# A change to a kernel

A Trainium2 kernel in Tile. Each change is traced through the code before it is run; then its result is given, and at the end why.

## The inputs

From the reference program:

~~~python
D_MODEL = 1024
BATCH = 1
SEQ = 256
DEPTH = 2
CHUNK = 64
Q_BLOCK = 128
EPS = 1e-6
ROPE_BASE = 10000.0
RET_HEADS = 4
RET_DK = 128
RET_DV = 256
RET_QK = RET_HEADS * RET_DK
RET_V = RET_HEADS * RET_DV
LRU_WIDTH = D_MODEL
LRU_BLOCKS = 8
LRU_BW = LRU_WIDTH // LRU_BLOCKS
CONV_W = 4
LRU_C = 8.0
FOX_HEADS = 8
FOX_DH = 128
FOX_W = FOX_HEADS * FOX_DH
D_FF = 4 * D_MODEL
N_BRANCH = 3
SPLITS = (RET_QK, RET_QK, RET_V, RET_V, LRU_WIDTH, LRU_WIDTH, FOX_W, FOX_W, FOX_W, FOX_HEADS, N_BRANCH * D_MODEL)
D_IN = 2 * RET_QK + 2 * RET_V + 2 * LRU_WIDTH + 3 * FOX_W + FOX_HEADS + N_BRANCH * D_MODEL
kernel_name = 'chunk_causal_hybrid_retention_rglru_fox_block'
_drawn_inputs = setup_inputs
def setup_inputs(seed: int = 0) -> dict:
    key = jax.random.key(seed)
    ks = jax.random.split(key, 28)
    f32 = jnp.float32
    L, D = DEPTH, D_MODEL
    def nrm(k, shape, scale):
        return jax.random.normal(k, shape, f32) * scale
    a0 = jax.random.uniform(ks[14], (L, LRU_WIDTH), f32, 0.9, 0.999)
    s = a0 ** (1.0 / LRU_C)
    lam = jnp.log(s) - jnp.log1p(-s)
    return {
        'x': nrm(ks[0], (BATCH, SEQ, D), 1.0),
        'c': nrm(ks[1], (BATCH, D), 1.0),
        'ada_w': nrm(ks[2], (L, D, 6 * D), D ** -0.5),
        'ada_b': nrm(ks[3], (L, 6 * D), 0.02),
        'norm_pre_mix': 1.0 + nrm(ks[4], (L, D), 0.05),
        'norm_post_mix': 1.0 + nrm(ks[5], (L, D), 0.05),
        'norm_pre_mlp': 1.0 + nrm(ks[6], (L, D), 0.05),
        'norm_post_mlp': 1.0 + nrm(ks[7], (L, D), 0.05),
        'w_in': nrm(ks[8], (L, D, D_IN), D ** -0.5),
        'conv_w': nrm(ks[9], (L, CONV_W, LRU_WIDTH), CONV_W ** -0.5),
        'conv_b': nrm(ks[10], (L, LRU_WIDTH), 0.02),
        'lru_w_a': nrm(ks[11], (L, LRU_BLOCKS, LRU_BW, LRU_BW), LRU_BW ** -0.5),
        'lru_b_a': nrm(ks[12], (L, LRU_WIDTH), 0.02),
        'lru_w_x': nrm(ks[13], (L, LRU_BLOCKS, LRU_BW, LRU_BW), LRU_BW ** -0.5),
        'lru_b_x': nrm(ks[15], (L, LRU_WIDTH), 0.02),
        'lru_lambda': lam,
        'fox_b_f': jax.random.uniform(ks[16], (L, FOX_HEADS), f32, 1.0, 5.0),
        'ret_w_o': nrm(ks[17], (L, RET_V, D), RET_V ** -0.5),
        'lru_w_o': nrm(ks[18], (L, LRU_WIDTH, D), LRU_WIDTH ** -0.5),
        'fox_w_o': nrm(ks[19], (L, FOX_W, D), FOX_W ** -0.5),
        'w_out': nrm(ks[20], (L, D, D), D ** -0.5),
        'mlp_w1': nrm(ks[21], (L, D, D_FF), D ** -0.5),
        'mlp_w2': nrm(ks[22], (L, D_FF, D), D_FF ** -0.5),
    }
def setup_inputs(seed=0):
    import zlib
    import numpy as np
    out = dict(_drawn_inputs(seed))
    spreads = {}
    factors = {'conv_b': 3.109, 'lru_b_a': 34.473, 'lru_b_x': 8.0}
    for name, (base, spread) in spreads.items():
        noise = np.random.default_rng([zlib.crc32(name.encode()), seed]).standard_normal(out[name].shape)
        drawn = base * np.exp(spread * noise) if base else spread * noise
        out[name] = jnp.asarray(drawn.astype(out[name].dtype))
    for name, factor in factors.items():
        out[name] = (out[name] * factor).astype(out[name].dtype)
    return out
~~~

## The kernel

This version passes the check below.

~~~python
import math
from contextlib import ExitStack
import numpy as np
import concourse.bass as bass
import concourse.tile as tile
from concourse import mybir
from concourse._compat import with_exitstack
F32 = mybir.dt.float32
F32R = mybir.dt.float32r
I32 = mybir.dt.int32
BF16 = mybir.dt.bfloat16
AF = mybir.ActivationFunctionType
ALU = mybir.AluOpType
PSUM = bass.MemoryType.PSUM
KH = 4
NRAW = 5
NHL = 4
PL = None
ROW_SLOTS = {('rv', 0): (PL, PL), ('qk', 0): (PL, PL), ('rv', 1): ('T1', 'T2'), ('qk', 1): ('T3', 'T4'),
             ('rv', 2): (PL, PL), ('qk', 2): (PL, PL), ('rv', 3): ('T8', 'T10'), ('qk', 3): ('T5', 'T9')}
SLOTS = {('lru', 0): ('T3', 'T4'),
         ('rv', 0): ('T2', PL), ('rv', 1): (PL, PL), ('rv', 2): (PL, 'T6'), ('rv', 3): ('T9', 'T10'),
         ('w_o', 0): ('T5', 'T6'), ('w_o', 3): ('T8', 'T9'),
         ('w1', 0): ('T10', PL), ('w1', 1): (PL, PL), ('w1', 2): (PL, 'T6'), ('w1', 3): ('T5', 'T8'),
         ('w2', 14): ('T6', 'T9'), ('w2', 15): ('T10', 'T1')}
TRN = 3
TRF = (0, 3)
PIN = True
DEEP = ('w1', 'w2', 'w_f')
SPARE_SLOTS = (PL, PL, PL, PL, 'T6', 'T9', 'T10')
P = 128
D = 1024
KD = D // P
S = 256
L = 2
FF = 4 * D
NH_R = 4
NH_F = 8
C = 256
EPS = 1e-6
QSCALE = 128 ** -0.5
GELU_C = math.sqrt(2.0 / math.pi)
PARTS = {'sh_m': 0, 'sc_m': 1, 'gt_m': 2, 'sh_f': 3, 'sc_f': 4, 'gt_f': 5}
W_IN = {'rq': (0, 512), 'rk': (512, 512), 'rv': (1024, 1024), 'rg': (2048, 1024), 'lx': (3072, 1024),
        'ly': (4096, 1024), 'fq': (5120, 1024), 'fk': (6144, 1024), 'fv': (7168, 1024),
        'g0': (8200, 1024), 'g1': (9224, 1024), 'g2': (10248, 1024)}
FF_OFF = 8192
VEC = {}
_o = 0
for _n, _w in (('ada_b', 48), ('pre_mix', 8), ('post_mix', 8), ('pre_mlp', 8), ('post_mlp', 8), ('conv_w', 32),
               ('conv_b', 8), ('b_a', 8), ('b_x', 8), ('lam', 8), ('b_f', 8)):
    VEC[_n] = (_o, _w)
    _o += _w
NVEC = _o
CON = {}
_o = 0
for _n, _w in (('ident', 128), ('cos', 256), ('sin', 256), ('dec', NH_R * 256), ('mask', 256), ('tri', 256)):
    CON[_n] = (_o, _w)
    _o += _w
NCON = _o
def mix_order(l):
    first = 'g0 g0 g0 lx g0 lx g1 lx g1 lx lru' if l == 0 else \
            'rv rv rv rv rq rk g0 rq rk g0 lx g0 lx g0 lx g1 lx lru g1'
    rest = 'rg rg rg rg g1 w_r w_r w_r w_r g1 ly ly ly ly fq w_l w_l w_l w_l fv fv fv fv fq fq fq fk fk fk fk g2 g2 g2 ' \
           'g2 w_f w_f w_f w_f w_o w_o w_o w_o'
    order = first.split() + rest.split()
    return [(n, order[:i].count(n)) for i, n in enumerate(order)]
def mlp_order():
    w1 = lambda g: [('w1', 4 * g + c) for c in range(4)]
    w2 = lambda g: [('w2', 4 * g + c) for c in range(4)]
    return w1(0) + w1(1) + w2(0) + w1(2) + w2(1) + w1(3) + w2(2) + w2(3)
def wide(name, cix):
    return name in ('rv', 'w_o', 'w2') or (name == 'w1' and cix < 4)
def weight_order():
    order = [o for c in range(4) for o in (('ada', 0, 'sc_m', c), ('ada', 0, 'sh_m', c), ('rows', 0, 'rv', c),
                                           ('rows', 0, 'qk', c))]
    def spread(l, gem, ada, lo, hi):
        at = [lo + (hi - lo) * i // max(len(ada), 1) for i in range(len(ada))]
        for i, (n, c) in enumerate(gem):
            order.append(('gemm', l, n, c))
            while at and at[0] <= i:
                at.pop(0)
                order.append(ada.pop(0))
        assert not ada
    for l in range(L):
        n = len(mix_order(l))
        spread(l, mix_order(l), [('ada', l, p, c) for p in ('gt_m', 'sc_f', 'sh_f') for c in range(4)], n - 25, n - 8)
        parts = [(l, 'gt_f')] + ([(l + 1, 'sc_m'), (l + 1, 'sh_m')] if l + 1 < L else [])
        spread(l, mlp_order(), [('ada',) + p + (c,) for p in parts for c in range(4)], 5, 25)
    return order
ORDER = weight_order()
@with_exitstack
def trunk_kernel(ctx, tc, x, c, vec, con, ffw, wts, out):
    nc = tc.nc
    cpool = ctx.enter_context(tc.tile_pool(name="cpool", bufs=1))
    wp = ctx.enter_context(tc.tile_pool(name="wp", bufs=2))
    up = ctx.enter_context(tc.tile_pool(name="up", bufs=1))
    tp = ctx.enter_context(tc.tile_pool(name="tp", bufs=2))
    sp = ctx.enter_context(tc.tile_pool(name="sp", bufs=2))
    pg = ctx.enter_context(tc.tile_pool(name="pg", bufs=2, space=PSUM))
    pa = ctx.enter_context(tc.tile_pool(name="pa", bufs=4, space=PSUM))
    dp = ctx.enter_context(tc.tile_pool(name="dp", bufs=2, space=bass.MemoryType.DRAM))
    pz = ctx.enter_context(tc.tile_pool(name="pz", bufs=2, space=PSUM))
    V, A, T = nc.vector, nc.scalar, nc.tensor
    csb = cpool.tile([P, NCON], F32, name="csb")
    vsb = cpool.tile([P, L, NVEC], F32, name="vsb")
    sir = cpool.tile([P, D], F32, name="sir")
    xs = cpool.tile([P, 2, D], F32, name="xs")
    ccol = sp.tile([P, KD], F32, name="ccol")
    nc.sync.dma_start(ccol, c)
    nc.sync.dma_start(csb[:, :P], con[:, :P])
    for t in range(2):
        nc.sync.dma_start(xs[:, t, :], x[t])
    nc.sync.dma_start(vsb, vec)
    def cn(name):
        o, w = CON[name]
        return csb[:, o:o + w]
    def vc(l, name):
        o, w = VEC[name]
        return vsb[:, l, o:o + w]
    ident = cn('ident')
    ones = cpool.tile([P, P], F32, name="ones")
    V.memset(ones, 1.0)
    col1 = cpool.tile([P, 1], F32, name="col1")
    V.memset(col1, 1.0)
    mhalf = cpool.tile([P, 8], F32, name="mhalf")
    V.memset(mhalf, -0.5)
    lf = cpool.tile([P, 2, P], F32, name="lf")
    V.memset(lf, 0.0)
    NPT = 2
    pth = [cpool.tile([P, 512], F32R, name=f"pth{i}") for i in range(NPT)]
    ptl = [cpool.tile([P, 512], F32R, name=f"ptl{i}") for i in range(NPT)]
    sel = cpool.tile([P, NH_F, P], F32R, name="sel")
    def log1p(e, n):
        d = sp.tile([P, 16], F32, name="lp_d", tag="lp_d")[:, :n]
        z = sp.tile([P, 16], F32, name="lp_z", tag="lp_z")[:, :n]
        w = sp.tile([P, 16], F32, name="lp_w", tag="lp_w")[:, :n]
        p = sp.tile([P, 16], F32, name="lp_p", tag="lp_p")[:, :n]
        V.tensor_scalar(d, e, 2.0, None, ALU.add)
        V.reciprocal(d, d)
        V.tensor_tensor(z, e, d, ALU.mult)
        V.tensor_tensor(w, z, z, ALU.mult)
        V.tensor_scalar(p, w, 1.0 / 15, None, ALU.mult)
        for k in (13, 11, 9, 7, 5, 3):
            V.scalar_tensor_tensor(p, p, 1.0 / k, w, ALU.add, ALU.mult)
        V.scalar_tensor_tensor(p, p, 1.0, z, ALU.add, ALU.mult)
        return p
    def rstd(total, n, scale, eng=nc.gpsimd):
        v = sp.tile([P, 8], F32, name="rs_v", tag="rs_v")[:, :n]
        r = sp.tile([P, 8], F32, name="rs_r", tag="rs_r", bufs=4)[:, :n]
        eng.tensor_scalar(v, total, scale, EPS, ALU.mult, ALU.add)
        nc.gpsimd.tensor_tensor(r, v, mhalf[:, :n], ALU.pow)
        return r
    def sumsq(ms, sq, first, last):
        nc.gpsimd.tensor_tensor(sq[:, 0, :], sq[:, 0, :], sq[:, 1, :], ALU.add)
        for j in range(2):
            T.matmul(ms[:, j:j + 1], sq[:, 0, j * P:(j + 1) * P], col1, start=(first and j == 0),
                     stop=(last and j == 1), skip_group_check=True)
    pos = [0]
    def raw_half(i, extra=None):
        n = C if extra is None else C + NH_F
        t = wp.tile([P, KH, n], F32, name="wraw", tag="wraw", bufs=NRAW)
        src = wts[pos[0], i]
        if extra is None:
            nc.sync.dma_start(t.rearrange("p k c -> p (k c)"), src)
        else:
            nc.sync.dma_start(t[:, :, :C], src.rearrange("p (k c) -> p k c", k=KH))
            nc.sync.dma_start(t[:, :, C:], extra[:, i * KH:(i + 1) * KH, :])
        return t
    spare = [0]
    def load_split(l, name, cix, rows=False, between=None):
        parts = []
        for i in range(2):
            t = raw_half(i, ffw[l] if (name, cix) == ('fv', 0) else None)
            n = t.shape[-1]
            if rows:
                own = ROW_SLOTS[name, cix][i]
            elif (name, cix) in SLOTS:
                own = SLOTS[name, cix][i]
            elif name in ('w1', 'w2') and (name, cix) < ('w2', 12):
                own = SPARE_SLOTS[spare[0] % len(SPARE_SLOTS)]
                spare[0] += 1
            else:
                own = PL
            if own:
                both = U(own, [P, 2, KH, C], F32R, "wown")
                hi, lo = both[:, 0], both[:, 1]
            else:
                hi = wp.tile([P, KH, n], F32R, name="whi", tag="whi", bufs=NHL)
                lo = wp.tile([P, KH, n], F32R, name="wlo", tag="wlo", bufs=NHL)
            A.copy(hi, t)
            if between and i == 0:
                between()
            V.tensor_tensor(lo, t, hi.bitcast(F32), ALU.subtract)
            parts.append((hi, lo))
        pos[0] += 1
        if rows:
            return [[p.rearrange("p (k j) c -> p k (j c)", k=2) for p in hl] for hl in parts]
        if wide(name, cix):
            parts = [[p.rearrange("p (k j) c -> p k (j c)", k=2) for p in hl] for hl in parts]
            return [(parts[k // 2][0][:, k % 2, :], parts[k // 2][1][:, k % 2, :]) for k in range(KH)]
        return [(parts[k // KH][0][:, k % KH, :], parts[k // KH][1][:, k % KH, :]) for k in range(KD)]
    mods = {l: cpool.tile([P, 48], F32, name=f"mod{l}") for l in range(L)}
    def silu_rows():
        th = sp.tile([P, KD], F32, name="cth")
        A.activation(th, ccol, AF.Tanh, scale=0.5)
        V.scalar_tensor_tensor(th, th, 1.0, ccol, ALU.add, ALU.mult)
        for j, copy in ((0, A.copy), (1, V.tensor_copy)):
            ps = pa.tile([P, 4, P], F32, name="crp", tag="a")
            for k in range(4):
                T.transpose(ps[:, k, :], th[:, 4 * j + k:4 * j + k + 1].to_broadcast([P, P]), ident)
            copy(sir[:, j * 512:(j + 1) * 512], ps.rearrange("p k c -> p (k c)"))
    def mod_bias(l, o, n, src):
        V.tensor_tensor(mods[l][:, o:o + n], src, vc(l, 'ada_b')[:, o:o + n], ALU.add)
    def ada_step(l, part, cix):
        m = sp.tile([P, 2], F32, name="mcol")
        for j in range(2):
            t = raw_half(j).rearrange("p k c -> p (k c)")
            V.scalar_tensor_tensor(t, t, 0.5, sir, ALU.mult, ALU.mult, accum_out=m[:, j:j + 1])
        pos[0] += 1
        mod_bias(l, PARTS[part] * 8 + 2 * cix, 2, m)
    ahead = []
    def prefetch(n=2):
        while len(ahead) < n and pos[0] < len(ORDER):
            o = ORDER[pos[0]]
            if o[0] == 'gemm':
                ahead.append((o[1:], load_split(*o[1:])))
            else:
                ada_step(*o[1:])
    def weight(l, name, cix):
        prefetch(3 if name in DEEP else 2)
        key, w = ahead.pop(0)
        assert key == (l, name, cix), (key, l, name, cix)
        return w
    sides = []
    BAR = object()
    class Side:
        def __init__(self, gen, *after):
            self.gen, self.after, self.done = gen, after, False
            sides.append(self)
        def step(self):
            if any(not a.done for a in self.after):
                return BAR
            c = next(self.gen, None)
            if c is None:
                self.done = True
                sides.remove(self)
                return 0.0
            return c
    def side(budget=None):
        if budget is None:
            while sides:
                sides[0].step()
            return
        i = 0
        while budget > 0 and i < len(sides):
            n, c = len(sides), sides[i].step()
            if c is BAR:
                i += 1
            elif len(sides) == n:
                budget -= c
    def finish(s):
        while not s.done:
            for x in sides[:sides.index(s) + 1]:
                x.step()
    def mod(l, part):
        return mods[l][:, PARTS[part] * 8:PARTS[part] * 8 + 8]
    def mm3(ps, ah, al, bh, bl, start, stop, **kw):
        T.matmul(ps, ah, bh, start=start, stop=False, **kw)
        T.matmul(ps, ah, bl, start=False, stop=False, **kw)
        T.matmul(ps, al, bh, start=False, stop=stop, **kw)
    def gemm(w, xh, xl, ps=None, start=True, stop=True):
        if ps is None:
            ps = pg.tile([P, 2, S], F32, name="ps", tag="g")
        for k in range(KD):
            for m in range(2):
                ms = slice(m * P, (m + 1) * P)
                mm3(ps[:, m, :], w[k][0][:, ms], w[k][1][:, ms], xh[:, k, :], xl[:, k, :],
                    start and k == 0 and m == 0, stop and k == KD - 1 and m == 1, skip_group_check=True)
        return ps
    def gemm_n(w, xh, xl, ps=None):
        if ps is None:
            ps = pg.tile([P, 2, C], F32, name="ps", tag="g")
        for k in range(KD):
            for t in range(2):
                tk = slice(t * P, (t + 1) * P)
                own = type(ps) is list
                mm3(ps[t] if own else ps[:, t, :], xh[:, k, tk], xl[:, k, tk], w[k][0], w[k][1],
                    k == 0 and (own or t == 0), k == KD - 1 and (own or t == 1), skip_group_check=True)
        return ps
    def gemm_wide(i, w, xh, xl, ps, t, start, stop):
        tk = slice(t * P, (t + 1) * P)
        for k in range(KH):
            kx = KH * (i // 2) + k
            mm3(ps, xh[:, kx, tk], xl[:, kx, tk], w[k][0], w[k][1], start and kx == 0, stop and kx == KD - 1)
    def quad_banks(*pools):
        return [[pool.tile([P, 512], F32, name="ps", tag=tag) for j in range(2)] for pool, tag in pools]
    def last_quad(ws, xh, xl, nm, banks, start):
        for t in range(2):
            for i in range(4):
                if (t, i) == (1, 3):
                    nm.transposes(0)
                gemm_wide(i, ws[i], xh, xl, banks[t][i % 2], t, start, True)
            for j in range(2):
                nm.chunk(banks[t][j], j, t)
            nm.finish(t)
    def first_quad(l, name, nm, evac):
        ws = [weight(l, name, i) for i in range(4)]
        banks = quad_banks((pg, "g"), (pa, "a"))
        for t in range(2):
            for i in range(4):
                if (t, i) == (0, 3):
                    nm.transposes(1)
                gemm_wide(i, ws[i], *nm.h, banks[t][i % 2], t, True, True)
            for j in range(2):
                evac(banks[t][j], t, j)
    def U(tag, shape, dt, name):
        return up.tile(shape, dt, name=name, tag=tag)
    def tmp(tag, name, dt=F32, shape=(P, 2, S), **kw):
        return tp.tile(list(shape), dt, name=name, tag=tag, **kw)
    def pre_scale(l, sub, a):
        V.scalar_tensor_tensor(a, mod(l, 'sc_' + sub), 1.0, vc(l, 'pre_mix' if sub == 'm' else 'pre_mlp'),
                               ALU.add, ALU.mult)
    def new_h():
        return (U("hh", [P, KD, S], F32R, "hh"), U("hl", [P, KD, S], F32R, "hl"))
    def square_sum(x, acc):
        j = tp.tile([P, D], BF16, name="junk", tag="t0")[:, :x.shape[-1]]
        A.activation(j, x, AF.Square, accum_out=acc)
    def transposed(x, k0, out, pin=False):
        pt = pz.tile([P, 4, P], F32, name="xT", tag="z")
        for k in range(4):
            i = T.transpose(pt[:, k, :], x[:, (k0 + k) * P:(k0 + k + 1) * P], ident)
            if pin and k == 0:
                tc.keep_in_program_order(i)
        out(pt, k0)
    def first_rows():
        silu_rows()
        xn = U("T6", [P, 2, D], F32, "xn")
        xr = U("T7", [P, KD, S], F32, "xr")
        def norm(t):
            ss = sp.tile([P, 1], F32, name="ss1")
            square_sum(xs[:, t, :], ss)
            r = rstd(ss, 1, 1.0 / D)
            V.tensor_scalar(xn[:, t, :], xs[:, t, :], r, None, ALU.mult)
            for k0 in (0, 4):
                transposed(xn[:, t, :], k0, lambda pt, k0: A.copy(xr[:, k0:k0 + 4, t * P:(t + 1) * P], pt))
        a = sp.tile([P, KD], F32, name="a0")
        hh, hl = new_h()
        for s in range(4):
            for t, part in enumerate(('sc_m', 'sh_m')):
                if s == 0:
                    norm(t)
                ada_step(0, part, s)
            ks = slice(2 * s, 2 * s + 2)
            sh = mod(0, 'sh_m')
            def rows():
                V.scalar_tensor_tensor(a[:, ks], mod(0, 'sc_m')[:, ks], 1.0, vc(0, 'pre_mix')[:, ks], ALU.add,
                                       ALU.mult)
                for k in (2 * s, 2 * s + 1):
                    f = tmp("t1", "hf")
                    A.activation(hh[:, k, :], xr[:, k, :], AF.Identity, bias=sh[:, k:k + 1], scale=a[:, k:k + 1])
                    V.tensor_scalar(f[:, 0, :], xr[:, k, :], a[:, k:k + 1], sh[:, k:k + 1], ALU.mult, ALU.add)
                    V.tensor_tensor(hl[:, k, :], f[:, 0, :], hh[:, k, :].bitcast(F32), ALU.subtract)
            w = load_split(0, 'rv', s, True, rows)
            if s == 0:
                rv = [[pool.tile([P, 2, C], F32, name="rvp", tag=tag) for pool, tag in ((pg, "g"), (pz, "z"))]
                      for t in range(2)]
                qk = [[pa.tile([P, 2, S], F32, name="qkp", tag="a") for i in range(2)] for j in range(2)]
            for j in range(2):
                for t in range(2):
                    tk = slice(t * P, (t + 1) * P)
                    for kk in range(2):
                        k = 2 * s + kk
                        mm3(rv[t][j].rearrange("p h c -> p (h c)"), hh[:, k, tk], hl[:, k, tk], w[j][0][:, kk, :],
                            w[j][1][:, kk, :], k == 0, k == KD - 1)
            w = load_split(0, 'qk', s, True)
            if s == 3:
                nc.sync.dma_start(csb[:, P:5 * P], con[:, P:5 * P])
                prefetch(1)
                nc.sync.dma_start(csb[:, 5 * P:], con[:, 5 * P:])
            for j in range(2):
                for i in range(2):
                    for kk in range(2):
                        k = 2 * s + kk
                        for m in range(2):
                            cs = slice((2 * i + m) * P, (2 * i + m + 1) * P)
                            mm3(qk[j][i][:, m, :], w[j][0][:, kk, cs], w[j][1][:, kk, cs], hh[:, k, :], hl[:, k, :],
                                k == 0 and m == 0, k == KD - 1 and m == 1, skip_group_check=True)
        return (hh, hl), rv, qk
    class Norms:
        def __init__(self, l, sub, nxt, tags):
            self.nxt = nxt
            n = 24 if nxt else 8
            cols = sp.tile([P, 24], F32, name="rcols")
            V.tensor_tensor(cols[:, 0:8], mod(l, 'gt_' + sub), vc(l, 'post_mix' if sub == 'm' else 'post_mlp'),
                            ALU.mult)
            if nxt:
                pre_scale(*nxt, cols[:, 8:16])
                V.tensor_copy(cols[:, 16:24], mod(nxt[0], 'sh_' + nxt[1]))
            pt = pz.tile([24, P], F32, name="rT", tag="z")
            T.transpose(pt[:n, :], cols[:, :n], ident)
            row = sp.tile([24, P], F32, name="rrow", bufs=1)
            A.copy(row[:n], pt[:n])
            d = dp.tile([24, P], F32, name="drow")
            nc.sync.dma_start(d[:n], row[:n])
            r1 = U(tags[0], [P, 2, D], F32, "rows1")
            self.g = r1[:, 0, :]
            def spread(dst, i):
                src = d[8 * i:8 * i + 8].rearrange("a b -> (a b)")[None, :].to_broadcast([P, D])
                nc.sync.dma_start(dst, src)
            spread(self.g, 0)
            if nxt:
                r2 = U(tags[1], [P, 2, D], F32, "rows2")
                self.a, self.sh = r1[:, 1, :], r2[:, 0, :]
                spread(self.a, 1)
                spread(self.sh, 2)
                self.tmp = r2[:, 1, :]
            self.y = U(tags[2], [P, 2, D], F32, "y")
            self.ss = sp.tile([P, 2, 2], F32, name="ss")
            self.h = None
        def chunk(self, ps, i, t):
            cs = slice(i * 2 * C, (i + 1) * 2 * C)
            square_sum(ps, self.ss[:, t, i:i + 1])
            if i == 1:
                s1 = sp.tile([P, 1], F32, name="s1")
                nc.gpsimd.tensor_tensor(s1, self.ss[:, t, 0:1], self.ss[:, t, 1:2], ALU.add)
                self.r = rstd(s1, 1, 1.0 / D)
            V.tensor_tensor(self.y[:, t, cs], ps, self.g[:, cs], ALU.mult)
        def finish(self, t):
            xt = xs[:, t, :]
            for cs in (slice(0, 512), slice(512, D)):
                V.scalar_tensor_tensor(xt[:, cs], self.y[:, t, cs], self.r, xt[:, cs], ALU.mult, ALU.add)
                if not self.nxt:
                    nc.sync.dma_start(out[t][:, cs], xt[:, cs])
            if not self.nxt:
                return
            if self.h is None:
                self.h = new_h()
            hh, hl = self.h
            s2 = sp.tile([P, 1], F32, name="s2")
            square_sum(xt, s2)
            V.tensor_tensor(self.tmp, xt, self.a, ALU.mult)
            r = rstd(s2, 1, 1.0 / D)
            for cs in (slice(0, 512), slice(512, D)):
                f = self.tmp[:, cs]
                V.scalar_tensor_tensor(f, f, r, self.sh[:, cs], ALU.mult, ALU.add)
        def transposes(self, t):
            if not self.nxt:
                return
            hh, hl = self.h
            tk = slice(t * P, (t + 1) * P)
            def put(pt, k0):
                ks = slice(k0, k0 + 4)
                A.copy(hh[:, ks, tk], pt)
                V.tensor_tensor(hl[:, ks, tk], pt, hh[:, ks, tk].bitcast(F32), ALU.subtract)
            for k0 in (0, 4):
                transposed(self.tmp, k0, put, PIN)
    sp2 = cpool.tile([P, L, 8], F32, name="sp2")
    sp4 = cpool.tile([P, L, 8], F32, name="sp4")
    hba = cpool.tile([P, L, 8], F32, name="hba")
    hbx = cpool.tile([P, L, 8], F32, name="hbx")
    def late_consts():
        pin = tc.keep_in_program_order
        for t in pth + ptl:
            pin(A.copy(t[:, 0:P], lf[:, 0, :]))
        for i in range(NH_F):
            pin(A.mul(sel[:, i, :], ident[:, i:i + 1].to_broadcast([P, P]), -1.0))
        lam = vsb[:, :, VEC['lam'][0]:VEC['lam'][0] + 8]
        e = sp.tile([P, L, 8], F32, name="lam_e")
        pin(A.activation(e, lam, AF.Abs))
        A.activation(e, e, AF.Exp, scale=-1.0)
        p = log1p(e.rearrange("p l k -> p (l k)"), 16).rearrange("p (l k) -> p l k", l=L)
        n = sp.tile([P, L, 8], F32, name="lam_n")
        pin(V.tensor_scalar(n, lam, -1.0, 0.0, ALU.mult, ALU.max))
        V.scalar_tensor_tensor(n, p, 2.0, n, ALU.mult, ALU.add)
        V.tensor_scalar(sp2, n, 2.0, None, ALU.mult)
        V.tensor_scalar(sp4, n, -4.0, None, ALU.mult)
        pin(V.tensor_scalar(hba, vsb[:, :, VEC['b_a'][0]:VEC['b_a'][0] + 8], 0.5, None, ALU.mult))
        pin(V.tensor_scalar(hbx, vsb[:, :, VEC['b_x'][0]:VEC['b_x'][0] + 8], 0.5, None, ALU.mult))
    ptc = [0]
    def next_pt():
        i = ptc[0] % NPT
        ptc[0] += 1
        return pth[i], ptl[i]
    LONG = ('lx', 'ly')
    BUDGET = {'lx': 0.6, 'rq': 0.8, 'rk': 0.8, 'rv': 1.6, 'g0': 3.0, 'rg': 1.4, 'w_r': 2.4, 'ly': 0.8, 'g1': 3.0,
              'w_l': 1.7, 'fq': 2.4, 'fv': 2.4, 'fk': 2.4, 'g2': 3.0, 'w_f': 1.2, 'w_o': 1.0}
    def mixer(l, nm, h=None, rvp=None, qkp=None):
        hh, hl = h or nm.h
        def G(name, i, x=None, natural=False):
            side(BUDGET[name])
            w = weight(l, name, i)
            ps = pa.tile([P, 2, S], F32, name="ps", tag="a") if name in LONG else None
            return (gemm_n if natural else gemm)(w, *(x or (hh, hl)), ps)
        def pair(i):
            return slice(2 * i, 2 * i + 2)
        def lo(out, x, hi):
            V.tensor_tensor(out, x, hi.bitcast(F32), ALU.subtract)
        u = U("T6", [P, KD, S], F32, "lru_u")
        ta = U("T7", [P, KD, S], F32, "lru_t")
        aa = U("T8", [P, KD, S], F32, "lru_a")
        wc = vc(l, 'conv_w').rearrange("p (i k) -> p i k", i=4)
        wl = []
        def lru_gates(i):
            ks = pair(i)
            uh = tmp("uh", "uh", F32R, bufs=1)
            ul = tmp("ul", "ul", F32R, bufs=1)
            A.copy(uh, u[:, ks, :])
            lo(ul, u[:, ks, :], uh)
            yield 0.6
            yield BAR
            pss = []
            for g in range(2):
                ps = pa.tile([P, 2, S], F32, name="lg", tag="a")
                pss.append(ps)
                for m in range(2):
                    k = 2 * i + m
                    cs = slice(g * P, (g + 1) * P)
                    mm3(ps[:, m, :], wl[0][k][0][:, cs], wl[0][k][1][:, cs], uh[:, m, :], ul[:, m, :], True, True)
            ti = tmp("t1", "ti")
            for m in range(2):
                k = 2 * i + m
                A.activation(aa[:, k, :], pss[0][:, m, :], AF.Tanh, bias=hba[:, l, k:k + 1], scale=0.5)
                A.activation(ti[:, m, :], pss[1][:, m, :], AF.Tanh, bias=hbx[:, l, k:k + 1], scale=0.5)
                A.activation(ta[:, k, :], aa[:, k, :], AF.Tanh, bias=sp2[:, l, k:k + 1], scale=sp2[:, l, k:k + 1])
                A.activation(aa[:, k, :], aa[:, k, :], AF.Exp, bias=sp4[:, l, k:k + 1], scale=sp4[:, l, k:k + 1])
            V.scalar_tensor_tensor(u[:, ks, :], ti, 1.0, u[:, ks, :], ALU.add, ALU.mult)
            yield 0.6
            V.scalar_tensor_tensor(aa[:, ks, :], aa[:, ks, :], 1.0, ta[:, ks, :], ALU.add, ALU.mult)
            yield 0.6
            V.tensor_scalar(aa[:, ks, :], aa[:, ks, :], -1.0, 1.0, ALU.mult, ALU.add)
            V.tensor_scalar(ta[:, ks, :], ta[:, ks, :], 0.0, None, ALU.max)
            yield 0.7
        def recurrence():
            tc.keep_in_program_order(A.activation(ta, ta, AF.Sqrt, scale=1.0 / 16))
            yield 0.0
            for i in range(4):
                ks = pair(i)
                V.scalar_tensor_tensor(ta[:, ks, :], aa[:, ks, :], 1.0, ta[:, ks, :], ALU.add, ALU.mult)
                yield 0.6
                V.tensor_tensor(u[:, ks, :], u[:, ks, :], ta[:, ks, :], ALU.mult)
                yield 0.6
                for m in (2 * i, 2 * i + 1):
                    V.tensor_tensor_scan(u[:, m, :], aa[:, m, :], u[:, m, :], 0.0, ALU.mult, ALU.add)
                    yield 0.6
        qk = {}
        vh = U("T3", [P, 2, D], F32R, "rvh")
        vl = U("T4", [P, 2, D], F32R, "rvl")
        dec = cn('dec').rearrange("p (h q) -> p h q", h=NH_R)
        ret = {}
        def ret_head(h):
            if h == 0:
                ret['o'] = U("T5", [P, NH_R, 2, S], F32, "ro_o")
                ret['ms'] = pz.tile([P, 2 * NH_R], F32, name="msr", tag="z")
            ps = pa.tile([P, 512], F32, name="rs", tag="a")
            for kb, off in ((1, 0), (0, S)):
                rq, rk = qk['rq'], qk['rk']
                mm3(ps[:, off:off + S], rk[:, 0, h, kb * P:(kb + 1) * P], rk[:, 1, h, kb * P:(kb + 1) * P],
                    rq[:, 0, h, :], rq[:, 1, h, :], True, True)
            pr = tmp("t2", "pr", shape=(P, 384))
            V.tensor_tensor(pr[:, 0:P], ps[:, P:S], dec[:, h, 0:P], ALU.mult)
            V.tensor_tensor(pr[:, P:384], ps[:, S:512], dec[:, h, :], ALU.mult)
            ph, pl = next_pt()
            A.copy(ph[:, P:512], pr)
            lo(pl[:, P:512], pr, ph[:, P:512])
            yield 1.1
            yield BAR
            po = pa.tile([P, 2, S], F32, name="ropv", tag="a")
            for d in range(2):
                cs = slice(h * 256 + d * P, h * 256 + (d + 1) * P)
                for kb, off in ((0, S), (1, 0)):
                    mm3(po[:, d, :], vh[:, kb, cs], vl[:, kb, cs], ph[:, off:off + S], pl[:, off:off + S], kb == 0,
                        kb == 1)
            sq = tmp("t0", "sq")
            A.activation(sq, po, AF.Square)
            A.copy(ret['o'][:, h], po)
            yield BAR
            sumsq(ret['ms'][:, 2 * h:2 * h + 2], sq, h == 0, h == NH_R - 1)
            yield 0.0
        def ret_norm():
            o = ret['o']
            rr = rstd(ret['ms'], 2 * NH_R, 1.0 / 256, V)
            V.tensor_scalar(rr, rr, 0.5, None, ALU.mult)
            yield BAR
            for g in range(2):
                R = pa.tile([P, 2, S], F32, name="Rr", tag="a")
                for i in range(4):
                    T.transpose(R[:, i // 2, (i % 2) * P:(i % 2 + 1) * P],
                                rr[:, 4 * g + i:4 * g + i + 1].to_broadcast([P, P]), ident)
                for m in range(2):
                    h = 2 * g + m
                    V.tensor_tensor(o[:, h], o[:, h], R[:, m, None, :].to_broadcast([P, 2, S]), ALU.mult)
                yield 1.2
        cum = []
        def forget(z):
            e = sp.tile([P, 2, NH_F], F32, name="ffe")
            V.tensor_tensor(z, z, vc(l, 'b_f')[:, None, :].to_broadcast([P, 2, NH_F]), ALU.add)
            A.activation(e, z, AF.Abs)
            A.activation(e, e, AF.Exp, scale=-1.0)
            yield 0.2
            yield BAR
            p1 = log1p(e.rearrange("p t h -> p (t h)"), 16).rearrange("p (t h) -> p t h", t=2)
            V.tensor_scalar(z, z, 0.0, None, ALU.min)
            V.scalar_tensor_tensor(lf[:, :, 0:NH_F], p1, -2.0, z, ALU.mult, ALU.add)
            yield 1.5
            for _ in range(4):
                yield BAR
            pc = pz.tile([P, S], F32, name="pc", tag="z")
            T.matmul(pc, lf[:, 0, :], cn('tri'), start=True, stop=False, skip_group_check=True)
            T.matmul(pc[:, P:], lf[:, 1, :], cn('tri')[:, :P], start=False, stop=True, skip_group_check=True)
            ch = tmp("ch", "ch", F32R, (P, S), bufs=1)
            cl = tmp("cl", "cl", F32R, (P, S), bufs=1)
            A.copy(ch, pc)
            lo(cl, pc, ch)
            cum.extend((ch, cl))
            yield 0.4
        def rv_evac(ps, h, t):
            mu = sp.tile([P, 2], F32, name="mu", bufs=4)
            V.tensor_reduce(mu, ps, mybir.AxisListType.X, ALU.add)
            V.tensor_scalar(mu, mu, -1.0 / 256, None, ALU.mult)
            for i in range(2):
                cs = slice(h[i] * C, (h[i] + 1) * C)
                A.activation(vh[:, t[i], cs], ps[:, i, :], AF.Identity, bias=mu[:, i:i + 1])
                V.scalar_tensor_tensor(vl[:, t[i], cs], ps[:, i, :], mu[:, i:i + 1], vh[:, t[i], cs].bitcast(F32),
                                       ALU.add, ALU.subtract)
        if rvp:
            for j in range(2):
                for t in range(2):
                    rv_evac(rvp[t][j], (2 * j, 2 * j + 1), (t, t))
        else:
            first_quad(l, 'rv', nm, lambda ps, t, j: rv_evac(ps.rearrange("p (h c) -> p h c", h=2), (2 * j, 2 * j + 1),
                                                             (t, t)))
        qk.update(rq=U("T1", [P, 2, NH_R, S], F32R, "rq"), rk=U("T2", [P, 2, NH_R, S], F32R, "rk"))
        heads = []
        def rope(name, i, ps):
            t = qk[name]
            sw = tmp("t1", "sw")
            A.copy(sw[0:64], ps[64:128])
            A.copy(sw[64:128], ps[0:64])
            r = tmp("t2", "ro")
            V.tensor_tensor(r, ps, cn('cos')[:, None, :].to_broadcast([P, 2, S]), ALU.mult)
            V.tensor_tensor(sw, sw, cn('sin')[:, None, :].to_broadcast([P, 2, S]), ALU.mult)
            yield 1.2
            V.tensor_tensor(r, r, sw, ALU.add)
            A.copy(t[:, 0, pair(i), :], r)
            lo(t[:, 1, pair(i), :], r, t[:, 0, pair(i), :])
            yield 1.2
        def add_heads(i, *after):
            heads.extend(Side(ret_head(h), *after, *heads[h - NPT:h - NPT + 1]) for h in (2 * i, 2 * i + 1))
            if i == 1:
                heads.append(Side(ret_norm(), *heads))
        gate = {}
        def gate_evac(b, i):
            if i == 0:
                gate[b] = U("T9" if b else "T10", [P, KD, S], F32, "gate")
            A.activation(gate[b][:, pair(i), :], G(f'g{b}', i), AF.Tanh, scale=0.5)
        def merge(b, wname, i, y):
            ps = G(wname, i, y)
            ks = pair(i)
            mg = gate[0][:, ks, :]
            if b == 0:
                V.scalar_tensor_tensor(mg, mg, 1.0, ps, ALU.add, ALU.mult)
                return
            t = tmp("t1", "mt")
            V.scalar_tensor_tensor(t, gate[b][:, ks, :], 1.0, ps, ALU.add, ALU.mult)
            V.tensor_tensor(mg, mg, t, ALU.add)
        def conv(i):
            ps = G('lx', i)
            for m in range(2):
                k = 2 * i + m
                A.activation(u[:, k, :], ps[:, m, :], AF.Identity, bias=vc(l, 'conv_b')[:, k:k + 1],
                             scale=wc[:, 3, k:k + 1])
            for s in (1, 2, 3):
                for m in range(2):
                    k = 2 * i + m
                    V.scalar_tensor_tensor(u[:, k, s:], ps[:, m, :S - s], wc[:, 3 - s, k:k + 1], u[:, k, s:],
                                           ALU.mult, ALU.add)
        def ret_gate(i, y):
            ps = G('rg', i)
            th = tmp("t1", "th")
            A.activation(th, ps, AF.Tanh, scale=0.5)
            V.scalar_tensor_tensor(th, th, 1.0, ps, ALU.add, ALU.mult)
            V.tensor_tensor(th, th, ret['o'][:, i], ALU.mult)
            A.copy(y[0][:, pair(i), :], th)
            lo(y[1][:, pair(i), :], th, y[0][:, pair(i), :])
        def gelu_gate(i, y):
            ps = G('ly', i)
            g = tmp("t1", "ge")
            A.activation(g, ps, AF.Square, scale=math.sqrt(0.044715))
            V.scalar_tensor_tensor(g, g, 1.0, ps, ALU.add, ALU.mult)
            A.activation(g, g, AF.Tanh, scale=GELU_C)
            V.scalar_tensor_tensor(g, g, 1.0, ps, ALU.add, ALU.mult)
            V.tensor_tensor(g, g, u[:, pair(i), :], ALU.mult)
            A.copy(y[0][:, pair(i), :], g)
            lo(y[1][:, pair(i), :], g, y[0][:, pair(i), :])
        def fox_q(i, qh, ql):
            ps = G('fq', i)
            A.mul(qh[:, pair(i), :], ps, QSCALE)
            V.scalar_tensor_tensor(ql[:, pair(i), :], ps, QSCALE, qh[:, pair(i), :].bitcast(F32), ALU.mult,
                                   ALU.subtract)
        def fox_v(i, vh, vl):
            cs = slice(i * C, (i + 1) * C)
            if i:
                ps = G('fv', i, natural=True)
                A.copy(vh[:, :, cs], ps)
                lo(vl[:, :, cs], ps, vh[:, :, cs])
                return
            side(BUDGET['fv'])
            pf = [pa.tile([P, C + NH_F], F32, name="pf", tag="a") for t in range(2)]
            gemm_n(weight(l, 'fv', 0), hh, hl, pf)
            z = sp.tile([P, 2, NH_F], F32, name="ffz")
            for t in range(2):
                A.copy(vh[:, t, cs], pf[t][:, :C])
                lo(vl[:, t, cs], pf[t][:, :C], vh[:, t, cs])
                V.tensor_copy(z[:, t, :], pf[t][:, C:])
            Side(forget(z))
        def fox_k(i, kh, kl):
            ps = G('fk', i)
            A.copy(kh[:, pair(i), :], ps)
            lo(kl[:, pair(i), :], ps, kh[:, pair(i), :])
            Side(fox(i))
        mk = cn('mask')
        def fox(i):
            ss, sms = [], []
            for m in range(2):
                h = 2 * i + m
                ps = pa.tile([P, 2, S], F32, name="fs", tag="a")
                for qb in range(2):
                    qs = slice(qb * P, (qb + 1) * P)
                    T.matmul(ps[:, qb, :], sel[:, h, :], cum[0], start=True, stop=False)
                    T.matmul(ps[:, qb, :], sel[:, h, :], cum[1], start=False, stop=False)
                    mm3(ps[:, qb, :], fq[0][:, h, qs], fq[1][:, h, qs], fk[0][:, h, :], fk[1][:, h, :], False, True)
                s = tmp("t2", "sm", shape=(P, 384))
                mx = sp.tile([P, 2], F32, name="mx")
                sm = sp.tile([P, 2], F32, name="sm_")
                ss.append(s)
                sms.append(sm)
                V.tensor_tensor_reduce(out=s[:, 0:P], in0=ps[:, 0, 0:P], in1=mk[:, P:S], scale=1.0, scalar=-3e38,
                                       op0=ALU.add, op1=ALU.max, accum_out=mx[:, 0:1])
                V.tensor_tensor_reduce(out=s[:, P:384], in0=ps[:, 1, :], in1=mk, scale=1.0, scalar=-3e38,
                                       op0=ALU.add, op1=ALU.max, accum_out=mx[:, 1:2])
                V.tensor_scalar(mx, mx, -1.0, None, ALU.mult)
                A.activation(s[:, 0:P], s[:, 0:P], AF.Exp, bias=mx[:, 0:1], accum_out=sm[:, 0:1])
                A.activation(s[:, P:384], s[:, P:384], AF.Exp, bias=mx[:, 1:2], accum_out=sm[:, 1:2])
                yield 0.7
            for s, sm in zip(ss, sms):
                V.reciprocal(sm, sm)
                V.tensor_scalar(s[:, 0:P], s[:, 0:P], sm[:, 0:1], None, ALU.mult)
                V.tensor_scalar(s[:, P:384], s[:, P:384], sm[:, 1:2], None, ALU.mult)
            yield 1.0
            yield BAR
            pts = []
            for s in ss:
                pt = pa.tile([P, 512], F32, name="ft", tag="a")
                T.transpose(pt[:, P:2 * P], s[:, 2 * P:3 * P], ident)
                T.transpose(pt[:, 2 * P:3 * P], s[:, 0:P], ident)
                T.transpose(pt[:, 3 * P:4 * P], s[:, P:2 * P], ident)
                ph, pl = next_pt()
                pts.append((ph, pl))
                A.copy(ph[:, P:512], pt[:, P:512])
                lo(pl[:, P:512], pt[:, P:512], ph[:, P:512])
                yield 0.5
            yield BAR
            po = pa.tile([P, 2, S], F32, name="fo", tag="a")
            for m in range(2):
                h = 2 * i + m
                ph, pl = pts[m]
                cs = slice(h * P, (h + 1) * P)
                for kb, off in ((0, S), (1, 0)):
                    mm3(po[:, m, :], fv[0][:, kb, cs], fv[1][:, kb, cs], ph[:, off:off + S], pl[:, off:off + S], kb == 0,
                        kb == 1)
            A.copy(yf[0][:, pair(i), :], po)
            lo(yf[1][:, pair(i), :], po, yf[0][:, pair(i), :])
            yield 0.6
        if qkp:
            for i in range(2):
                add_heads(i, *[Side(rope(n, i, qkp[j][i])) for j, n in enumerate(('rq', 'rk'))])
            late_consts()
        for n, i in mix_order(l):
            if n in ('rq', 'rk'):
                for _ in rope(n, i, G(n, i)):
                    pass
                if n == 'rk':
                    add_heads(i)
            elif n in ('g0', 'g1', 'g2'):
                gate_evac(int(n[1]), i)
            elif n == 'lx':
                conv(i)
            elif n == 'lru':
                for h in heads[:NH_R]:
                    finish(h)
                wl.append(weight(l, 'lru', 0))
                gs = [Side(lru_gates(j)) for j in range(4)]
            elif n == 'rg':
                if i == 0:
                    finish(heads[-1])
                    yr = U("T1", [P, KD, S], F32R, "yrh"), U("T2", [P, KD, S], F32R, "yrl")
                ret_gate(i, yr)
            elif n == 'w_r':
                if i == 0:
                    rec = Side(recurrence(), *gs)
                merge(0, 'w_r', i, yr)
            elif n == 'ly':
                if i == 0:
                    finish(rec)
                    yl = U("T3", [P, KD, S], F32R, "ylh"), U("T4", [P, KD, S], F32R, "yll")
                gelu_gate(i, yl)
            elif n == 'w_l':
                merge(1, 'w_l', i, yl)
            elif n == 'fq':
                if i == 0:
                    fq = U("T1", [P, NH_F, S], F32R, "fqh"), U("T2", [P, NH_F, S], F32R, "fql")
                fox_q(i, *fq)
            elif n == 'fv':
                if i == 0:
                    fv = U("T3", [P, 2, D], F32R, "fvh"), U("T4", [P, 2, D], F32R, "fvl")
                fox_v(i, *fv)
            elif n == 'fk':
                if i == 0:
                    fk = U("T5", [P, NH_F, S], F32R, "fkh"), U("T6", [P, NH_F, S], F32R, "fkl")
                    yf = U("T7", [P, KD, S], F32R, "yfh"), U("T8", [P, KD, S], F32R, "yfl")
                fox_k(i, *fk)
            elif n == 'w_f':
                if i == 0:
                    side()
                    mh, ml = U("T1", [P, KD, S], F32R, "mh"), U("T2", [P, KD, S], F32R, "ml")
                    nm = Norms(l, 'm', (l, 'f'), ("T3", "T4", "T7"))
                merge(2, 'w_f', i, yf)
                ks = pair(i)
                A.mul(mh[:, ks, :], gate[0][:, ks, :], 0.5)
                V.scalar_tensor_tensor(ml[:, ks, :], gate[0][:, ks, :], 0.5, mh[:, ks, :].bitcast(F32), ALU.mult,
                                       ALU.subtract)
        ws = [weight(l, 'w_o', i) for i in range(4)]
        last_quad(ws, mh, ml, nm, quad_banks((pa, "a"), (pa, "a")), True)
        return nm
    def mlp(l, nm):
        hh, hl = nm.h
        nxt = (l + 1, 'm') if l + 1 < L else None
        hid = {}
        def new_hid(g):
            ta, tb = (("T1", "T2"), ("T3", "T4"))[g % 2]
            hid[g] = (U(ta, [P, KD, S], F32R, "mih"), U(tb, [P, KD, S], F32R, "mil"))
        def keep(g, ks, tk, f):
            hi, lo = hid[g][0][:, ks, tk], hid[g][1][:, ks, tk]
            A.copy(hi, f)
            V.tensor_tensor(lo, f, hi.bitcast(F32), ALU.subtract)
        def act(ps):
            r = tmp("t1", "mr", shape=ps.shape)
            A.activation(r, ps, AF.Relu)
            f = tmp("t2", "mf", shape=ps.shape)
            V.tensor_tensor(f, r, r, ALU.mult)
            return f
        new_hid(0)
        def first_act(ps, t, j):
            f = act(ps)
            pt = pa.tile([P, 4, P], F32, name="hT", tag="a")
            for m in range(4):
                T.transpose(pt[:, m, :], f[:, m * P:(m + 1) * P], ident)
            keep(0, slice(4 * j, 4 * j + 4), slice(t * P, (t + 1) * P), pt)
        first_quad(l, 'w1', nm, first_act)
        banks = quad_banks((pa, "a"), (pa, "a"))
        for name, i in mlp_order()[4:28]:
            w = weight(l, name, i)
            g, cix = divmod(i, 4)
            if name == 'w1':
                if cix == 0:
                    new_hid(g)
                keep(g, slice(2 * cix, 2 * cix + 2), slice(0, S), act(gemm(w, hh, hl)))
                continue
            for t in range(2):
                gemm_wide(cix, w, *hid[g], banks[t][cix % 2], t, g == 0, False)
        nm = Norms(l, 'f', nxt, ("T7", "T8", "T5"))
        last_quad([weight(l, 'w2', 12 + i) for i in range(4)], *hid[3], nm, banks, False)
        return nm
    nm = None
    for l in range(L):
        nm = mlp(l, mixer(l, nm) if l else mixer(l, None, *first_rows()))
    assert pos[0] == len(ORDER)
def constants():
    f32 = np.float32
    inv = (f32(10000.0) ** (-np.arange(64, dtype=f32) / f32(64))).astype(f32)
    ang = (np.arange(S, dtype=f32)[None, :] * inv[:, None]).astype(f32)
    cs, sn = np.cos(ang.astype(np.float64)), np.sin(ang.astype(np.float64))
    con = np.zeros((P, NCON), np.float64)
    def put(name, a):
        o, w = CON[name]
        con[:, o:o + w] = a
    put('ident', np.eye(P))
    put('cos', np.concatenate([cs, cs]))
    put('sin', np.concatenate([-sn, sn]))
    k = np.arange(P)[:, None]
    q = np.arange(S)[None, :]
    dec = []
    for h in range(NH_R):
        g = 1.0 - 2.0 ** (-5.0 - h)
        d = np.where(k // 64 <= q // 64, g ** np.abs(q - k), 0.0) * QSCALE
        dec.append(d)
    put('dec', np.concatenate(dec, 1))
    put('mask', np.where(q - P <= k, 0.0, -1e30))
    put('tri', np.where(k <= q, 1.0, 0.0))
    return con.astype(f32)
def layout(inputs):
    a = {n: np.asarray(v) for n, v in inputs.items()}
    f32 = np.float32
    def cols(v):
        return v.reshape(-1, P).T
    x = np.ascontiguousarray(a['x'].reshape(2, P, D))
    c = np.ascontiguousarray(a['c'].reshape(KD, P).T)
    vec = np.zeros((P, L, NVEC), f32)
    names = {'ada_b': 'ada_b', 'pre_mix': 'norm_pre_mix', 'post_mix': 'norm_post_mix', 'pre_mlp': 'norm_pre_mlp',
             'post_mlp': 'norm_post_mlp', 'conv_w': 'conv_w', 'conv_b': 'conv_b', 'b_a': 'lru_b_a', 'b_x': 'lru_b_x',
             'lam': 'lru_lambda'}
    for l in range(L):
        for n, src in names.items():
            o, w = VEC[n]
            vec[:, l, o:o + w] = cols(a[src][l].reshape(-1))
        o, w = VEC['b_f']
        vec[:, l, o:o + w] = a['fox_b_f'][l][None, :]
    ffw = np.ascontiguousarray(a['w_in'][:, :, FF_OFF:FF_OFF + NH_F].reshape(L, KD, P, NH_F).transpose(0, 2, 1, 3))
    wts = np.empty((len(ORDER), 2, P, KH * C), f32)
    for i, o in enumerate(ORDER):
        l = o[1]
        if o[0] == 'rows':
            s = W_IN['rv' if o[2] == 'rv' else 'rq'][0]
            w = a['w_in'][l][o[3] * C:(o[3] + 1) * C, s:s + D]
            wts[i] = w.reshape(2, P, 2, 512).transpose(2, 1, 0, 3).reshape(2, P, KH * C)
            continue
        if o[0] == 'ada':
            s = PARTS[o[2]] * D + o[3] * C
            w = a['ada_w'][l][:, s:s + C]
            wts[i] = w.T.reshape(2, P, D)
            continue
        n, j = o[2], o[3]
        if n == 'lru':
            w = np.concatenate([a['lru_w_a'][l], a['lru_w_x'][l]], 2).reshape(D, C)
        elif n in W_IN:
            w = a['w_in'][l][:, W_IN[n][0]:W_IN[n][0] + W_IN[n][1]]
        elif n == 'w1':
            w = a['mlp_w1'][l]
        elif n == 'w2':
            w, j = a['mlp_w2'][l][j // 4 * D:(j // 4 + 1) * D], j % 4
        else:
            w = a[{'w_r': 'ret_w_o', 'w_l': 'lru_w_o', 'w_f': 'fox_w_o', 'w_o': 'w_out'}[n]][l]
        if wide(n, j):
            w = w[j // 2 * 512:(j // 2 + 1) * 512, j % 2 * 512:(j % 2 + 1) * 512]
            wts[i] = w.reshape(2, 2, P, 512).transpose(0, 2, 1, 3).reshape(2, P, KH * C)
        else:
            w = w if n == 'lru' else w[:, j * C:(j + 1) * C]
            wts[i] = w.reshape(2, KH, P, C).transpose(0, 2, 1, 3).reshape(2, P, KH * C)
    return {'x': x, 'c': c, 'vec': vec, 'con': constants(), 'ffw': ffw, 'wts': wts}
def kernel(**inputs):
    import concourse.bacc as bacc
    from concourse.bass_utils import run_bass_kernel_spmd
    nc = bacc.Bacc("TRN2", target_bir_lowering=False, num_devices=1)
    arrays, args = {}, []
    for name, a in layout(inputs).items():
        arrays[f"in_{name}_dram"] = a
        args.append(nc.dram_tensor(f"in_{name}_dram", a.shape, mybir.dt.from_np(a.dtype), kind="ExternalInput").ap())
    args.append(nc.dram_tensor("out_0_dram", (2, P, D), F32, kind="ExternalOutput").ap())
    with tile.TileContext(nc) as tc:
        trunk_kernel(tc, *args)
    r = run_bass_kernel_spmd(nc, [arrays], core_ids=[0])
    o = r.results[0]["out_0_dram"]
    return np.asarray(o).reshape(1, S, D)
~~~

## The check

Each version is built for the chip and then run in the instruction-level simulator with its race detector on. The run must end, and the outputs must be finite and agree with the reference within bounds. A version can fail by a data race, a semaphore race, a deadlock, NaN or inf, wrong values, a read of memory that it has not written, or a refusal by the build. The simulator fills memory that was never written with NaN and refuses most reads of bytes that still belong to an earlier tile. Tile gives a tile its slot at its first write; tiles of one tag take their slots in the order in which the code first writes them, while other ready work may be reordered; a deadlock over slots is found when the kernel is built.

## Change 1, to the kernel above

~~~diff
--- before.py
+++ after.py
@@ -84,7 +84,7 @@
         assert not ada
     for l in range(L):
         n = len(mix_order(l))
-        spread(l, mix_order(l), [('ada', l, p, c) for p in ('gt_m', 'sc_f', 'sh_f') for c in range(4)], n - 25, n - 8)
+        spread(l, mix_order(l), [('ada', l, p, c) for p in ('gt_m', 'sc_f', 'sh_f') for c in range(4)], n - 22, n - 5)
         parts = [(l, 'gt_f')] + ([(l + 1, 'sc_m'), (l + 1, 'sh_m')] if l + 1 < L else [])
         spread(l, mlp_order(), [('ada',) + p + (c,) for p in parts for c in range(4)], 5, 25)
     return order
~~~

### Trace

1. The diff has one hunk, in `weight_order`. The bounds given to `spread` for the mixer's twelve adaLN steps go from `n - 25, n - 8` to `n - 22, n - 5`. This permutes `ORDER`, which fixes both the host layout of `wts` and the issue order of `ada_step`. The places touched are the `wraw` ring order, `sir` reads and `mods[l]` columns 16 to 23 (gt_m), 32 to 39 (sc_f) and 24 to 31 (sh_f). No shape, pool, tag or bank changes.

2. Lengths. For l = 0, `first` has 11 names and `rest` has 42, so n = 53. For l = 1, `first` has 19, so n = 61. The tail of `rest` is four g2, four w_f, four w_o. So g2 holds indices n-12 to n-9, w_f holds n-8 to n-5 and w_o holds n-4 to n-1.

3. Positions. `at` is `lo + (hi - lo) * i // 12` with width 17, giving offsets 0, 1, 2, 4, 5, 7, 8, 9, 11, 12, 14, 15.
   - Before the change, the last one was n-25+15 = n-10, after the g2 tile with cix 2.
   - Now the list runs n-22, n-21, n-20, n-18, n-17, n-15, n-14, n-13, n-11, n-10, n-8, n-7.

   The parts go gt_m (0 to 3), sc_f (4 to 7), sh_f (8 to 11). So sh_f c=2 is queued after w_f 0, and sh_f c=3 after w_f 1.

4. Does the altered order break bookkeeping? `assert not ada` holds, since the last position n-7 is below n. `layout` and `raw_half` both index by position in `ORDER`, so the weights stay matched. GEMM order is unchanged, so `assert key == (l, name, cix)` holds too. The extra `wraw` tiles between w_f tiles are consumed by their own `scalar_tensor_tensor`, so the ring of 5 turns over. None of this fails.

5. Who needs sh_f, and when? At `n == 'w_f'`, `i == 0`, the code runs `side()` and then `nm = Norms(l, 'm', (l, 'f'), ...)`, before `merge(2, 'w_f', i, yf)`. The constructor executes `V.tensor_copy(cols[:, 16:24], mod(nxt[0], 'sh_' + nxt[1]))`, which reads all eight columns 24 to 31 of `mods[l]`. The question is whether prefetching has issued all four sh_f steps by then.

6. Trace `prefetch` by hand. Its loop is `while len(ahead) < n`, so it stops directly after the GEMM that fills the list and leaves any ada entry behind it for the next call.
   - At `weight(g2, 2)`, index n-10, depth 2: `ahead` begins as [n-10]. The loop issues ada 9 (sh_f c=1), then loads n-9, and stops. The pop leaves [n-9].
   - At `weight(g2, 3)`, index n-9, depth 2: nothing is queued after n-9, so it loads n-8 (w_f 0). The length is 2 and the loop stops with `pos` at ada 10. The pop leaves [w_f 0].

   Then comes the `w_f` branch.

7. Could anything else advance `pos` before `Norms`? `side()` steps only the pending generators (`fox`, `forget` and the like), and none of those calls `weight` or `prefetch`. Depth 3 for `w_f` comes from `DEEP` inside `weight`, reached only through `merge` after the constructor. There `prefetch(3)` issues ada 10, loads w_f 1, issues ada 11 and loads w_f 2: both writes follow the read in program order.

8. What do those columns hold at the read? `mod_bias` writes two columns at `PARTS[part] * 8 + 2 * cix`: c=2 gives 28 and 29, c=3 gives 30 and 31. `mods[0]` comes from `cpool`, has no memset, and no other line writes those columns. So in layer 0, `tensor_copy` reads four columns per partition that have never been written. Tile tracks the later write as coming after this read, so no dependency can pull the values forward. The same holds for `mods[1]` columns 28 to 31 in layer 1.

9. Under the old placement, ada 11 followed n-10 and was issued in `weight(g2, 2)`, ahead of `Norms`. The gt_m and sc_f steps remain early enough: the last sc_f step follows n-13.

10. Weighing. The build has no evident reason to refuse: the tile has been partly written, and the late write merely orders after the read. The premature read is certain on every schedule. Left to flow, its NaN fill would pass through `rows2` into the MLP's `hh` and `hl`, so a NaN report is the nearest alternative label. The first event is the read of unwritten `mods[0]` columns 28 to 31 in the layer 0 `Norms`, so the forecast is failure by a read of never-written memory.

Verdict before the run: it reads memory that it has not written, or goes out of bounds (chance of passing: 2 in 100).

### Result

The version read memory that it had not written, or went out of bounds.

~~~text
RuntimeError: Attempt to read data for sbuf tensor mod0_104 (id: 20) accessed memory that's partially uninitialized
~~~

## Trying a fix

Steps 3, 5, 6 and 8 hold: the message's `mod0_104` is `mods[0]`, partially uninitialized in columns 28 to 31. `Norms` needs all twelve parts, so the last must be queued by n-9. Only the upper bound is at fault; `n - 7` supplies that and keeps the later start.

~~~diff
--- before.py
+++ after.py
@@ -85,5 +85,5 @@
     for l in range(L):
         n = len(mix_order(l))
-        spread(l, mix_order(l), [('ada', l, p, c) for p in ('gt_m', 'sc_f', 'sh_f') for c in range(4)], n - 22, n - 5)
+        spread(l, mix_order(l), [('ada', l, p, c) for p in ('gt_m', 'sc_f', 'sh_f') for c in range(4)], n - 22, n - 7)
         parts = [(l, 'gt_f')] + ([(l + 1, 'sc_m'), (l + 1, 'sh_m')] if l + 1 < L else [])
         spread(l, mlp_order(), [('ada',) + p + (c,) for p in parts for c in range(4)], 5, 25)
~~~

Width 15 gives offsets 0, 1, 2, 3, 5, 6, 7, 8, 10, 11, 12, 13, so the last step follows n-9. `weight` for g2 3 issues it before loading w_f 0, ahead of `Norms`, in both layers. Host layout follows `ORDER`, and every ada tile is consumed at once. The remaining risk is a slot or ring wait from the shifted interleaving, which looks small because no count or tile size changes. Chance of passing: 95 in 100.

The patched version passed the check.

The run confirms that with `n - 22, n - 7` the check no longer sees an early read; the patched version was not run on a chip. The patch cures the fault, since the last `sh_f` step is now issued before the constructor. It gives up the two placements inside w_f but keeps the later start, and ends one tile later than the kernel's first bounds. A `prefetch(3)` ahead of `Norms` might also serve; no run tried it.

## Why change 1 failed

Every column must be written before its reader in program order; the rule comes from the code and the message. `prefetch` issues an `ada` entry queued behind the filling gemm no earlier than the next `weight` call. The original `n - 25, n - 8` protected the read, because its last step was issued in the `g2` 2 call. A chip would be harmed: the code reads leftover SBUF bytes as shift values (not run).

The trace in hindsight. Step 6 decided it, with steps 3 and 5, and all three hold: the order of `prefetch` calls leaves two `sh_f` steps unissued when the constructor reads. The failing run bears out step 8 for `mods[0]`; its claim for `mods[1]` follows by the same arithmetic, but the run stopped before reaching it. The NaN route in step 10 was not reached either. The patched version passed with both layers' steps ending after n-9, exactly at the limit that step 6 implies: a step queued after n-8 would be issued too late. No step rested on left-out lines.

To carry over. When side work in a prefetched order is moved later, find the first reader of its full result and replay the prefetch depth up to that line.
